# A change to a kernel

A Trainium2 kernel in Tile. Each change is traced through the code before it is run; then its result is given, and at the end why.

## The inputs

From the reference program:

~~~python
D_MODEL = 2048
BATCH = 1
SEQ = 256
DEPTH = 1
DEC_BATCH = 1
DEC_SEQ = 32
PAST_LEN = 128
CHUNK = 64
CONV_WIDTH = 3
D_CONV = D_MODEL
N_CONV_GROUPS = 32
N_RET_HEADS = 8
RET_DK = D_MODEL // 16
RET_DV = D_MODEL // 8
D_RET_QK = N_RET_HEADS * RET_DK
D_RET_V = N_RET_HEADS * RET_DV
D_BRANCH = D_MODEL
ROPE_BASE = 10000.0
EPS = 1e-6
IN_SIZES = (D_CONV, D_CONV, D_CONV, D_CONV, D_RET_QK, D_RET_QK, D_RET_V, D_RET_V, D_MODEL, D_MODEL)
D_IN_TOTAL = sum(IN_SIZES)
SPLIT_POINTS = tuple(int(s) for s in np.cumsum(IN_SIZES)[:-1])
kernel_name = "hybrid_stream_conv_retention_step"
_drawn_inputs = setup_inputs
def setup_inputs(seed: int = 0) -> dict:
    key = jax.random.key(seed)
    ks = jax.random.split(key, 16)
    f32 = jnp.float32
    nrm = lambda k, shape, s: jax.random.normal(k, shape, f32) * s
    return {
        "x_prompt": nrm(ks[0], (BATCH, SEQ, D_MODEL), 1.0),
        "x_sample": nrm(ks[1], (DEC_BATCH, DEC_SEQ, D_MODEL), 1.0),
        "c_prompt": nrm(ks[2], (BATCH, D_MODEL), 1.0),
        "c_sample": nrm(ks[3], (DEC_BATCH, D_MODEL), 1.0),
        "state_conv": nrm(ks[4], (DEPTH, DEC_BATCH, CONV_WIDTH - 1, D_CONV), 1.0),
        "state_ret": nrm(ks[5], (DEPTH, DEC_BATCH, N_RET_HEADS, RET_DK, RET_DV), 1.0),
        "ada_w": nrm(ks[6], (DEPTH, D_MODEL, 3 * D_MODEL), 0.5 * D_MODEL ** -0.5),
        "ada_b": nrm(ks[7], (DEPTH, 3 * D_MODEL), 0.01),
        "norm_pre": 1.0 + nrm(ks[8], (DEPTH, D_MODEL), 0.02),
        "norm_post": 1.0 + nrm(ks[9], (DEPTH, D_MODEL), 0.02),
        "w_in": nrm(ks[10], (DEPTH, D_MODEL, D_IN_TOTAL), D_MODEL ** -0.5),
        "conv_w": nrm(ks[11], (DEPTH, CONV_WIDTH, D_CONV), CONV_WIDTH ** -0.5),
        "conv_b": nrm(ks[12], (DEPTH, D_CONV), 0.01),
        "w_branch": nrm(ks[13], (DEPTH, 2, D_BRANCH, D_MODEL), D_BRANCH ** -0.5),
        "w_out": nrm(ks[14], (DEPTH, D_MODEL, D_MODEL), D_MODEL ** -0.5),
    }
def setup_inputs(seed=0):
    import zlib
    import numpy as np
    out = dict(_drawn_inputs(seed))
    spreads = {}
    factors = {'norm_post': 8.0, 'conv_b': 8.0}
    for name, (base, spread) in spreads.items():
        noise = np.random.default_rng([zlib.crc32(name.encode()), seed]).standard_normal(out[name].shape)
        drawn = base * np.exp(spread * noise) if base else spread * noise
        out[name] = __import__('jax').numpy.asarray(drawn.astype(out[name].dtype))
    for name, factor in factors.items():
        out[name] = (out[name] * factor).astype(out[name].dtype)
    return out
~~~

## The kernel

This version passes the check below.

~~~python
from contextlib import ExitStack
import numpy as np
import concourse.bass as bass
import concourse.tile as tile
from concourse import mybir
from concourse.masks import make_identity
from concourse._compat import with_exitstack
F32 = mybir.dt.float32
F32R = mybir.dt.float32r
AF = mybir.ActivationFunctionType
ALU = mybir.AluOpType
PSUM = bass.MemoryType.PSUM
P = 128
D = 2048
NK = D // P
TP = 256
TS = 32
T = TP + TS
PAST = 128
CHUNK = 64
NH = 8
DK = 128
DV = 256
EPS = 1e-6
WC = 256
KH = 8
NQ = D // WC
RAW = 4
PARTS = 4
MORE_RAW, MORE_PARTS = 1, 2
PIECE = 1024
GROUPS = ((0, 4), (4, 8), (8, 12), (12, 16))
STEPS = [sum(2 * min(4, b - k) + 1 for k in range(a, b, 4)) for a, b in GROUPS]
R_SC, R_CW, R_CB, R_GP, R_AB = 0, 2, 5, 6, 7
NR = 8
O_B, O_CG, O_U, O_ZC = 0, D, 2 * D, 3 * D
O_Q = 4 * D
O_K = O_Q + NH * DK
O_V = O_K + NH * DK
O_ZR = O_V + NH * DV
O_MA = O_ZR + NH * DV
O_MB = O_MA + D
FIRST = (O_Q, O_K, O_V, O_V + 2 * WC)
PB = dict(v=2, kd=1, pr=1, state=1, qs=1)
FV = 2 * (len(FIRST) - 2)
DC = TP + P + TS
def tables():
    f = np.float32
    pos = np.concatenate([np.arange(TP), PAST + np.arange(TS)]).astype(f)
    inv = (10000.0 ** (-np.arange(0, DK, 2, dtype=f).astype(np.float64) / DK)).astype(f)
    ang = (pos[None, :] * inv[:, None]).astype(f).astype(np.float64)
    cos = np.concatenate([np.cos(ang), np.cos(ang)], 0)
    sin = np.concatenate([-np.sin(ang), np.sin(ang)], 0)
    rope = np.stack([cos, sin], 1).astype(f)
    lg = np.log(1.0 - 2.0 ** (-5.0 - np.arange(NH))).astype(f)
    def dec(n):
        return np.exp((lg.reshape((NH,) + (1,) * np.ndim(n)) * np.asarray(n, f)[None]).astype(np.float64))
    j = np.arange(TP)[:, None]
    i = np.arange(TP)[None, :]
    full = dec(np.abs(j - i)) * (j // CHUNK <= i // CHUNK)
    d = np.zeros((P, NH, DC), f)
    d[:, :, :TP] = full[:, :P, :].transpose(1, 0, 2)
    d[:, :, TP:TP + P] = full[:, P:, P:].transpose(1, 0, 2)
    k = np.arange(TS)
    d[:TS, :, TP + P:] = dec(np.abs(k[:, None] - k[None, :])).transpose(1, 0, 2)
    kd = np.ones((P, NH, 3), f)
    kd[:, :, 0] = dec(TP - 1.0 - np.arange(P)).T
    kd[:, :, 1] = dec(TP - 1.0 - P - np.arange(P)).T
    kd[:TS, :, 2] = dec(TS - 1.0 - k).T
    qd = np.broadcast_to(dec(k + 1.0)[None], (P, NH, TS)).astype(f)
    d, kd = (np.float32(DK ** -0.5) * a for a in (d, kd))
    blk = [float(x) for x in dec(np.float32(TS))]
    return np.ascontiguousarray(rope), d, kd, np.ascontiguousarray(qd), blk
@with_exitstack
def hybrid_step(ctx: ExitStack, tc, x_prompt, x_sample, c_prompt, c_sample, state_conv, state_ret,
                ada_w, ada_b, norm_pre, norm_post, w_in, conv_w, conv_b, w_branch, w_out,
                rope_t, dec_t, kdec_t, qdec_t, blk,
                y_prompt, y_sample, nc_prompt, nr_prompt, nc_sample, nr_sample):
    nc = tc.nc
    V, A, G = nc.vector, nc.scalar, nc.gpsimd
    const = ctx.enter_context(tc.tile_pool(name="const", bufs=1))
    wp = ctx.enter_context(tc.tile_pool(name="wp", bufs=2))
    big = ctx.enter_context(tc.tile_pool(name="big", bufs=1))
    tmp = ctx.enter_context(tc.tile_pool(name="tmp", bufs=2))
    acc = ctx.enter_context(tc.tile_pool(name="acc", bufs=4, space=PSUM))
    aux = ctx.enter_context(tc.tile_pool(name="aux", bufs=4, space=PSUM))
    def aux_tile():
        return aux.tile([P, 512], F32, name="aux", tag="aux")
    def acc_tile():
        return acc.tile([P, 512], F32, name="acc", tag="acc")
    def split(src, hi, lo):
        A.copy(out=hi, in_=src)
        V.tensor_tensor(out=lo, in0=src, in1=hi.bitcast(F32), op=ALU.subtract)
    turn, tails, more, count = [0], [], [], {}
    def buffer(tag, size, dtype, bufs, extra):
        n = count[tag] = count.get(tag, -1) + 1
        pool = more[0] if more and n % (bufs + extra) >= bufs else wp
        return pool.tile([P, size], dtype, name=tag, tag=tag, bufs=bufs if pool is wp else extra)
    def weights(w, k0, n, col, width):
        raw = buffer("raw", KH * WC, F32, RAW, MORE_RAW)
        v = raw[:, :n * width].rearrange("p (k c) -> p k c", k=n)
        nc.sync.dma_start(out=v, in_=w[k0 * P:(k0 + n) * P, col:col + width].rearrange("(k p) c -> p k c", p=P))
        return v
    def split_weights(raw):
        n, width = raw.shape[1:]
        m = min(n, PIECE // width)
        for k in range(0, n, m):
            m = min(m, n - k)
            hi = buffer("whi", PIECE, F32R, PARTS, MORE_PARTS)
            lo = buffer("wlo", PIECE, F32R, PARTS, MORE_PARTS)
            hi, lo = (t[:, :m * width].rearrange("p (k c) -> p k c", k=m) for t in (hi, lo))
            split(raw[:, k:k + m], hi, lo)
            yield k, hi, lo
    def accumulate(ps, hi, lo, f, k0, xh, xl, first, last):
        n = hi.shape[1]
        fs = slice(f * P, (f + 1) * P)
        for k in range(n):
            nc.tensor.matmul(ps, hi[:, k, fs], xh[:, k0 + k, :], start=first and k == 0, stop=False)
            nc.tensor.matmul(ps, hi[:, k, fs], xl[:, k0 + k, :], start=False, stop=False)
        for k in range(n):
            nc.tensor.matmul(ps, lo[:, k, fs], xh[:, k0 + k, :], start=False, stop=last and k == n - 1)
    later = iter(())
    def product(w, col, xh, xl):
        out = [acc_tile(), acc_tile()]
        for half in range(2):
            for k, hi, lo in split_weights(weights(w, half * KH, KH, col, WC)):
                kt = half * KH + k
                for f in range(2):
                    accumulate(out[f][:, :T], hi, lo, f, kt, xh, xl, kt == 0, kt + hi.shape[1] == NK)
            if half == 0 and tails:
                tails.pop(0)()
            turn[0] += 1
            if turn[0] % 2 == 0:
                next(later, None)
        return [o[:, :T] for o in out]
    ident = const.tile([P, P], F32, name="ident")
    make_identity(nc, ident)
    neghalf = const.tile([P, 3], F32, name="neghalf")
    V.memset(neghalf, -0.5)
    ones32 = const.tile([P, P], F32, name="ones32")
    V.memset(ones32, 1.0)
    ones = const.tile([P, P], F32R, name="ones")
    V.tensor_copy(ones, ones32)
    def rstd_of(ss, n, width):
        m = tmp.tile([P, 3], F32, name="ms", tag="ms")
        V.tensor_scalar(out=m[:, :width], in0=ss, scalar1=1.0 / n, scalar2=EPS, op0=ALU.mult, op1=ALU.add)
        r = tmp.tile([P, 3], F32, name="rstd", tag="rstd")
        G.tensor_tensor(out=r[:, :width], in0=m[:, :width], in1=neghalf[:, :width], op=ALU.pow)
        return r
    vecs = const.tile([P, NR, NK], F32, name="vecs")
    hh = big.tile([P, NK, T], F32R, name="hh", tag="hh")
    hl = big.tile([P, NK, T], F32R, name="hl", tag="hl")
    cs = const.tile([P, NK, 12], F32R, name="cs")
    sc = const.tile([P, NK, 2], F32, name="sc")
    early = ExitStack()
    fpool = early.enter_context(tc.tile_pool(name="firsts", bufs=1, side="right", reuse_waits="tile"))
    firsts = fpool.tile([P, 4 * len(FIRST), T], F32, name="firsts")
    rows_of = (P, P, TS)
    with tc.tile_pool(name="start", bufs=1, reuse_waits="tile") as st:
        more.append(st)
        A.preload_act_table(AF.Sigmoid)
        def rows(t, r, v, n):
            nc.sync.dma_start(out=t[r * NK:(r + n) * NK], in_=v.rearrange("(k p) -> k p", p=P))
        crows = st.tile([3 * NK, P], F32, name="crows")
        rows(crows, 0, c_prompt[0], 1)
        rows(crows, 1, c_sample[0], 1)
        rows(crows, 2, ada_b[0, D:2 * D], 1)
        x = st.tile([P, 3, D], F32, name="x")
        nc.sync.dma_start(out=x[:, 0, :], in_=x_prompt[0, 0:P])
        vrows = st.tile([NR * NK, P], F32, name="vrows")
        rows(vrows, R_SC, state_conv[0, 0].rearrange("r d -> (r d)"), 2)
        rows(vrows, R_CW, conv_w[0].rearrange("r d -> (r d)"), 3)
        rows(vrows, R_CB, conv_b[0], 1)
        rows(vrows, R_GP, norm_pre[0], 1)
        rows(vrows, R_AB, ada_b[0, 0:D], 1)
        nc.sync.dma_start(out=x[:, 1, :], in_=x_prompt[0, P:TP])
        nc.sync.dma_start(out=x[:TS, 2, :], in_=x_sample[0])
        vp = aux_tile()
        nc.tensor.transpose(out=vp[:, :3 * NK], in_=crows, identity=ident[:3 * NK, :3 * NK])
        cv = vp[:, :2 * NK].rearrange("p (b k) -> p k b", b=2)
        sg = st.tile([P, NK, 2], F32, name="sg")
        A.activation(sg, cv, AF.Sigmoid)
        V.tensor_tensor(out=sc, in0=cv, in1=sg, op=ALU.mult)
        V.memset(cs.bitcast(F32), 0.0)
        split(sc, cs[:, :, 4:6], cs[:, :, 6:8])
        ab1 = st.tile([P, NK], F32, name="ab1")
        V.tensor_scalar(out=ab1, in0=vp[:, 2 * NK:3 * NK], scalar1=1.0, scalar2=None, op0=ALU.add)
        xT = st.tile([P, NK, T], F32, name="xT")
        def load_x():
            vp = aux_tile()
            nc.tensor.transpose(out=vp[:, :NR * NK], in_=vrows, identity=ident)
            V.tensor_copy(vecs, vp[:, :NR * NK].rearrange("p (r k) -> p r k", r=NR))
        def norm_x():
            ss = st.tile([P, 3], F32, name="ss")
            V.memset(ss, 1.0)
            for g in range(3):
                n = rows_of[g]
                junk = xT.rearrange("p k t -> p (k t)")[:, g * T:g * T + D]
                A.activation(junk[:n], x[:n, g, :], AF.Square, accum_out=ss[:n, g:g + 1])
            rx = rstd_of(ss, D, 3)
            for g in range(3):
                n = rows_of[g]
                V.tensor_scalar(out=x[:n, g, :], in0=x[:n, g, :], scalar1=rx[:n, g:g + 1], scalar2=None, op0=ALU.mult)
        def turn_x(k):
            px = aux_tile()
            for g in range(3):
                n = rows_of[g]
                nc.tensor.transpose(out=px[:, g * P:g * P + n], in_=x[:n, g, k * P:(k + 1) * P], identity=ident[:n, :n])
            (A.copy if k % 2 else V.tensor_copy)(out=xT[:, k, :], in_=px[:, :T])
        def modulation(ka, n):
            pm = aux_tile()
            width = n * P
            step = KH * WC // width
            for part in range(2):
                rows_at = slice(4 - 4 * part, 12 - 4 * part)
                for k0 in range(0, NK, step):
                    for kb, hi, lo in split_weights(weights(ada_w[0], k0, step, (1 - part) * D + ka * P, width)):
                        for k in range(hi.shape[1]):
                            kt = k0 + kb + k
                            for w in (hi, lo):
                                nc.tensor.matmul(pm[:8, :width], cs[:, kt, rows_at], w[:, k, :],
                                                 start=(part == 0 and kt == 0 and w is hi),
                                                 stop=(part == 1 and kt == NK - 1 and w is lo))
                    yield
            ms = st.tile([8, 2 * WC], F32, name="modrow", tag="modrow", bufs=2)
            A.copy(out=ms[:, :width], in_=pm[:8, :width])
            yield
            po = aux_tile()
            for f in range(n):
                nc.tensor.transpose(out=po[:, 8 * f:8 * f + 8], in_=ms[:, f * P:(f + 1) * P], identity=ident[:8, :8])
            mod = st.tile([P, 4, 2, 2], F32, name="mod", tag="mod", bufs=2)
            V.tensor_reduce(out=mod[:, :n], in_=po[:, :8 * n].rearrange("p (f s r b) -> p f s b r", s=2, r=2, b=2),
                            axis=mybir.AxisListType.X, op=ALU.add)
            return mod[:, :n, 0, :], mod[:, :n, 1, :]
        def make_h(k0, k1):
            for ka in range(k0, k1, 4):
                n = min(4, k1 - ka)
                ks = slice(ka, ka + n)
                mul = st.tile([P, 4, 2], F32, name="mul", tag="mul", bufs=2)
                add = st.tile([P, 4, 2], F32, name="add", tag="add", bufs=2)
                scale, shift = yield from modulation(ka, n)
                def each(v):
                    return v.unsqueeze(2).broadcast_to([P, n, 2])
                V.tensor_tensor(out=mul[:, :n], in0=scale, in1=each(ab1[:, ks]), op=ALU.add)
                V.tensor_tensor(out=mul[:, :n], in0=mul[:, :n], in1=each(vecs[:, R_GP, ks]), op=ALU.mult)
                V.tensor_tensor(out=add[:, :n], in0=shift, in1=each(vecs[:, R_AB, ks]), op=ALU.add)
                for f in range(n):
                    kt = ka + f
                    h = st.tile([P, T], F32, name="h", tag="h", bufs=2)
                    for b, cols in ((0, slice(0, TP)), (1, slice(TP, T))):
                        if b:
                            V.tensor_scalar(out=h[:, cols], in0=xT[:, kt, cols], scalar1=mul[:, f, b:b + 1],
                                            scalar2=add[:, f, b:b + 1], op0=ALU.mult, op1=ALU.add)
                        else:
                            A.activation(h[:, cols], xT[:, kt, cols], AF.Identity, scale=mul[:, f, b:b + 1],
                                         bias=add[:, f, b:b + 1])
                    split(h, hh[:, kt, :], hl[:, kt, :])
        def first_products(g):
            k0, k1 = GROUPS[g]
            for c, col in enumerate(FIRST):
                ps = [acc_tile()[:, :T] for f in range(4)]
                for ka in range(k0, k1, 4):
                    n = min(4, k1 - ka)
                    for k, hi, lo in split_weights(weights(w_in[0], ka, n, col, 2 * WC)):
                        for f in range(4):
                            accumulate(ps[f], hi, lo, f, ka + k, hh, hl, ka + k == k0, ka + k + hi.shape[1] == k1)
                    yield
                for f in range(4):
                    sums = firsts[:, 4 * c + f, :]
                    if g == 0:
                        A.copy(out=sums, in_=ps[f])
                    else:
                        V.tensor_tensor(out=sums, in0=ps[f], in1=sums, op=ALU.add)
        h0 = make_h(*GROUPS[0])
        load_x()
        norm_x()
        for k in range(2):
            turn_x(k)
        for _ in range(STEPS[0] - 1):
            next(h0)
        for k in range(2, 6):
            turn_x(k)
        for _ in h0:
            pass
        for k in range(6, NK):
            turn_x(k)
        for g in range(len(GROUPS)):
            nxt = make_h(*GROUPS[g + 1]) if g + 1 < len(GROUPS) else iter(())
            total = 0 if g + 1 == len(GROUPS) else STEPS[g + 1]
            own = len(FIRST) * -(-(GROUPS[g][1] - GROUPS[g][0]) // 4)
            done = 0
            for i, _ in enumerate(first_products(g)):
                while done * (own - 1.5) < (i + 1) * total and next(nxt, 0) is None:
                    done += 1
            for _ in nxt:
                pass
        more.clear()
    ybig = ctx.enter_context(tc.tile_pool(name="ybig", bufs=1, reuse_waits="tile"))
    yh = ybig.tile([P, NK, T], F32R, name="yh", tag="yh")
    yl = ybig.tile([P, NK, T], F32R, name="yl", tag="yl")
    with tc.tile_pool(name="ret", bufs=2, reuse_waits="tile") as rp:
        rope = rp.tile([P, 2, T], F32, name="rope", bufs=1)
        A.dma_start(out=rope, in_=rope_t)
        kdec = rp.tile([P, NH, 3], F32, name="kdec", bufs=1)
        A.dma_start(out=kdec, in_=kdec_t)
        qdec = rp.tile([P, NH, TS], F32, name="qdec", bufs=1)
        A.dma_start(out=qdec, in_=qdec_t)
        def rotate(ps, out):
            sw = rp.tile([P, T], F32, name="sw")
            A.copy(out=sw[0:64], in_=ps[64:128])
            A.copy(out=sw[64:128], in_=ps[0:64])
            V.tensor_tensor(out=out, in0=ps, in1=rope[:, 0, :], op=ALU.mult)
            V.tensor_tensor(out=sw, in0=sw, in1=rope[:, 1, :], op=ALU.mult)
            V.tensor_tensor(out=out, in0=out, in1=sw, op=ALU.add)
            return out
        def turned(col, c, name, hp):
            if hp < 2:
                return [rotate(s, s) for s in (firsts[:, 4 * c + 2 * hp + f, :] for f in range(2))]
            return [rotate(ps, rp.tile([P, T], F32, name=name)) for ps in product(w_in[0], col + hp * WC, hh, hl)]
        def parts(shape, name):
            return [rp.tile(shape, F32R, name=name + p, bufs=PB[name]) for p in ("h", "l")]
        def add_product(ps, a, b, ai, bi, first, last):
            nc.tensor.matmul(ps, a[0][ai], b[0][bi], start=first, stop=False)
            nc.tensor.matmul(ps, a[0][ai], b[1][bi], start=False, stop=False)
            nc.tensor.matmul(ps, a[1][ai], b[0][bi], start=False, stop=last)
        def values(h):
            pv = [firsts[:, 8 + 2 * h + f] for f in range(2)] if h < FV else product(w_in[0], O_V + h * DV, hh, hl)
            va, vb = aux_tile(), aux_tile()
            for f in range(2):
                vt = pv[f]
                if h >= FV:
                    vt = rp.tile([P, T], F32, name="vt")
                    A.copy(out=vt, in_=pv[f])
                for g in range(2):
                    nc.tensor.transpose(out=va[:, g * DV + f * P:g * DV + (f + 1) * P], in_=vt[:, g * P:(g + 1) * P], identity=ident)
                nc.tensor.transpose(out=vb[:TS, f * P:(f + 1) * P], in_=vt[:, TP:T], identity=ident)
            v = parts([P, 3, DV], "v")
            split(va.rearrange("p (g e) -> p g e", g=2), v[0][:, 0:2, :], v[1][:, 0:2, :])
            split(vb[:TS, :DV], v[0][:TS, 2, :], v[1][:TS, 2, :])
            return v
        def gates(h):
            pz = product(w_in[0], O_ZR + h * DV, hh, hl)
            zs = rp.tile([P, 2, T], F32, name="zs", bufs=2)
            for f in range(2):
                A.activation(zs[:, f, :], pz[f][:, :T], AF.Sigmoid)
                V.tensor_tensor(out=zs[:, f, :], in0=pz[f][:, :T], in1=zs[:, f, :], op=ALU.mult)
            return zs
        def attend(h, q, k, v, zs):
            state = rp.tile([P, DV], F32, name="state", bufs=1)
            A.dma_start(out=state, in_=state_ret[0, 0, h])
            state2 = parts([P, DV], "state")
            split(state, *state2)
            dec = rp.tile([P, DC], F32, name="dec", bufs=1)
            A.dma_start(out=dec, in_=dec_t[:, h, :])
            pk = aux_tile()
            for g in range(3):
                n = rows_of[g]
                nc.tensor.transpose(out=pk[:n, g * P:(g + 1) * P], in_=k[:, g * P:g * P + n], identity=ident)
            kd = parts([P, 3, DK], "kd")
            for g in range(3):
                n = rows_of[g]
                src, by = pk[:n, g * P:(g + 1) * P], kdec[:n, h, g:g + 1]
                A.activation(kd[0][:n, g, :], src, AF.Identity, scale=by)
                V.scalar_tensor_tensor(out=kd[1][:n, g, :], in0=src, scalar=by, in1=kd[0][:n, g, :].bitcast(F32),
                                       op0=ALU.mult, op1=ALU.subtract)
            psc = aux_tile()
            nc.tensor.matmul(psc[:, 0:TP], k[:, 0:P], q[:, 0:TP], start=True, stop=True)
            nc.tensor.matmul(psc[:, TP:TP + P], k[:, P:TP], q[:, P:TP], start=True, stop=True)
            nc.tensor.matmul(psc[:TS, TP + P:DC], k[:, TP:T], q[:, TP:T], start=True, stop=True)
            pr = rp.tile([P, DC], F32, name="pr", bufs=1)
            V.tensor_tensor(out=pr[:, :TP + P], in0=psc[:, :TP + P], in1=dec[:, :TP + P], op=ALU.mult)
            V.tensor_tensor(out=pr[:TS, TP + P:], in0=psc[:TS, TP + P:DC], in1=dec[:TS, TP + P:], op=ALU.mult)
            pr2 = parts([P, DC], "pr")
            split(pr[:, :TP + P], pr2[0][:, :TP + P], pr2[1][:, :TP + P])
            split(pr[:TS, TP + P:], pr2[0][:TS, TP + P:], pr2[1][:TS, TP + P:])
            qs = rp.tile([P, TS], F32, name="qs")
            V.tensor_tensor(out=qs, in0=q[:, TP:T], in1=qdec[:, h, :], op=ALU.mult)
            qs2 = parts([P, TS], "qs")
            split(qs, *qs2)
            every, few = slice(None), slice(0, TS)
            pst = aux_tile()
            for g in range(2):
                add_product(pst[:, 0:DV], kd, v, (every, g), (every, g), g == 0, g == 1)
            add_product(pst[:, DV:2 * DV], kd, v, (few, 2), (few, 2), True, True)
            ns = rp.tile([P, 2, DV], F32, name="ns", bufs=1)
            A.copy(out=ns[:, 0, :], in_=pst[:, 0:DV])
            V.scalar_tensor_tensor(out=ns[:, 1, :], in0=state, scalar=blk[h], in1=pst[:, DV:2 * DV],
                                   op0=ALU.mult, op1=ALU.add)
            nc.sync.dma_start(out=nr_prompt[0, 0, h], in_=ns[:, 0, :])
            nc.sync.dma_start(out=nr_sample[0, 0, h], in_=ns[:, 1, :])
            po, ps = aux_tile(), aux_tile()
            add_product(po[:, 0:DV], pr2, v, (every, slice(0, P)), (every, 0), True, True)
            add_product(po[:, DV:2 * DV], pr2, v, (every, slice(P, TP)), (every, 0), True, False)
            add_product(po[:, DV:2 * DV], pr2, v, (every, slice(TP, TP + P)), (every, 1), False, True)
            add_product(ps[:TS, 0:DV], qs2, state2, (every,), (every,), True, False)
            add_product(ps[:TS, 0:DV], pr2, v, (few, slice(TP + P, DC)), (few, 2), False, True)
            so = rp.tile([P, 3], F32, name="so")
            V.memset(so, 1.0)
            on = rp.tile([P, 3, DV], F32, name="on", bufs=1)
            src = (po[:, 0:DV], po[:, DV:2 * DV], ps[:TS, 0:DV])
            for g in range(3):
                n = rows_of[g]
                A.activation(on[:n, g, :], src[g], AF.Square, accum_out=so[:n, g:g + 1])
            ro = rstd_of(so, DV, 3)
            for g in range(3):
                n = rows_of[g]
                V.tensor_scalar(out=on[:n, g, :], in0=src[g], scalar1=ro[:n, g:g + 1], scalar2=None, op0=ALU.mult)
            tails.append(lambda: finish(h, on, zs))
        def finish(h, on, zs):
            for f in range(2):
                py = aux_tile()
                for g in range(3):
                    n = rows_of[g]
                    nc.tensor.transpose(out=py[:, g * P:g * P + n], in_=on[:n, g, f * P:(f + 1) * P], identity=ident[:n, :n])
                y = rp.tile([P, T], F32, name="y")
                V.tensor_tensor(out=y, in0=py[:, :T], in1=zs[:, f, :], op=ALU.mult)
                split(y, yh[:, 2 * h + f, :], yl[:, 2 * h + f, :])
        for hp in range(NH // 2):
            qr = turned(O_Q, 0, "q", hp)
            kr = turned(O_K, 1, "k", hp)
            for f in range(2):
                h = 2 * hp + f
                v = values(h)
                zs = gates(h)
                attend(h, qr[f], kr[f], v, zs)
        tails.pop(0)()
    early.close()
    pbig = ctx.enter_context(tc.tile_pool(name="pbig", bufs=1, reuse_waits="tile"))
    part = pbig.tile([P, NK, T], F32, name="part", tag="part")
    gbc = pbig.tile([P, 2, D], F32, name="gbc", tag="gbc")
    def gate(q):
        cols = slice(q * WC, (q + 1) * WC)
        ga = gbc[:, :, cols]
        for half in range(2):
            for k in range(KH):
                kt = half * KH + k
                if k == 0:
                    raw = weights(ada_w[0], half * KH, KH, 2 * D + q * WC, WC)
                for b in range(2):
                    if kt == 0:
                        V.tensor_scalar(out=ga[:, b], in0=raw[:, k], scalar1=sc[:, kt, b:b + 1], scalar2=None, op0=ALU.mult)
                    else:
                        V.scalar_tensor_tensor(out=ga[:, b], in0=raw[:, k], scalar=sc[:, kt, b:b + 1],
                                               in1=ga[:, b], op0=ALU.mult, op1=ALU.add)
                if k % 4 == 3:
                    yield
        gh = gp.tile([P, 2, WC], F32R, name="gh", tag="gh")
        gl = gp.tile([P, 2, WC], F32R, name="gl", tag="gl")
        split(ga, gh, gl)
        pg = aux_tile()
        nc.tensor.matmul(pg, ones, gh.rearrange("p b c -> p (b c)"), start=True, stop=False)
        nc.tensor.matmul(pg, ones, gl.rearrange("p b c -> p (b c)"), start=False, stop=True)
        br = gp.tile([P, 2, WC], F32, name="br", tag="br")
        A.dma_start(out=br[:, 0, :], in_=ada_b[0:1, 2 * D + q * WC:2 * D + (q + 1) * WC].broadcast_to([P, WC]))
        A.dma_start(out=br[:, 1, :], in_=norm_post[0:1, cols].broadcast_to([P, WC]))
        for b in range(2):
            V.tensor_tensor(out=ga[:, b], in0=pg[:, b * WC:(b + 1) * WC], in1=br[:, 0, :], op=ALU.add)
            V.tensor_tensor(out=ga[:, b], in0=ga[:, b], in1=br[:, 1, :], op=ALU.mult)
        yield
    def gates_all():
        for q in range(NQ):
            yield from gate(q)
    later = gates_all()
    gp = pbig
    with tc.tile_pool(name="mrg", bufs=2, reuse_waits="tile") as mp:
        for q in range(NQ):
            pm = product(w_in[0], O_MB + q * WC, hh, hl)
            sg = []
            for f in range(2):
                s = mp.tile([P, T], F32, name="sgm", bufs=4)
                A.activation(s, pm[f][:, :T], AF.Sigmoid)
                sg.append(s)
            pb = product(w_branch[0, 1], q * WC, yh, yl)
            for f in range(2):
                V.tensor_tensor(out=part[:, 2 * q + f, :], in0=pb[f][:, :T], in1=sg[f], op=ALU.mult)
    ch = ybig.tile([P, NK, T], F32R, name="ch", tag="yh")
    cl = ybig.tile([P, NK, T], F32R, name="cl", tag="yl")
    HG = 2
    S0 = HG + TP
    GW = S0 + HG + TS
    with tc.tile_pool(name="cnv", bufs=2, reuse_waits="tile") as cp:
        last = cp.tile([P, NK, 4], F32, name="last", bufs=1)
        for q in range(NQ):
            pc = product(w_in[0], O_CG + q * WC, hh, hl)
            cg = []
            for f in range(2):
                c = cp.tile([P, T], F32, name="cg")
                A.copy(out=c, in_=pc[f][:, :T])
                cg.append(c)
            pu = product(w_in[0], O_U + q * WC, hh, hl)
            cv = []
            for f in range(2):
                kt = 2 * q + f
                g = cp.tile([P, GW], F32, name="g")
                V.memset(g[:, 0:HG], 0.0)
                V.tensor_copy(g[:, S0:S0 + HG], vecs[:, R_SC:R_SC + 2, kt])
                V.tensor_tensor(out=g[:, HG:S0], in0=pu[f][:, :TP], in1=cg[f][:, :TP], op=ALU.mult)
                V.tensor_tensor(out=g[:, S0 + HG:], in0=pu[f][:, TP:T], in1=cg[f][:, TP:], op=ALU.mult)
                V.tensor_copy(last[:, kt, 0:2], g[:, S0 - 2:S0])
                V.tensor_copy(last[:, kt, 2:4], g[:, GW - 2:GW])
                o = cp.tile([P, GW], F32, name="o")
                n = GW - 2
                V.tensor_scalar(out=o[:, :n], in0=g[:, 0:n], scalar1=vecs[:, R_CW, kt:kt + 1],
                                scalar2=vecs[:, R_CB, kt:kt + 1], op0=ALU.mult, op1=ALU.add)
                for j in (1, 2):
                    V.scalar_tensor_tensor(out=o[:, :n], in0=g[:, j:j + n], scalar=vecs[:, R_CW + j, kt:kt + 1],
                                           in1=o[:, :n], op0=ALU.mult, op1=ALU.add)
                cv.append(o)
            pz = product(w_in[0], O_ZC + q * WC, hh, hl)
            zz = []
            for f in range(2):
                z = cp.tile([P, T], F32, name="z")
                A.activation(z, pz[f][:, :T], AF.Sigmoid)
                V.tensor_tensor(out=z, in0=pz[f][:, :T], in1=z, op=ALU.mult)
                V.tensor_tensor(out=z[:, :TP], in0=z[:, :TP], in1=cv[f][:, :TP], op=ALU.mult)
                V.tensor_tensor(out=z[:, TP:], in0=z[:, TP:], in1=cv[f][:, S0:S0 + TS], op=ALU.mult)
                zz.append(z)
            pb = product(w_in[0], O_B + q * WC, hh, hl)
            for f in range(2):
                V.tensor_tensor(out=zz[f], in0=pb[f][:, :T], in1=zz[f], op=ALU.mult)
                split(zz[f], ch[:, 2 * q + f, :], cl[:, 2 * q + f, :])
        lr = cp.tile([4, D], F32, name="lr", bufs=1)
        for b in range(4):
            pl = aux_tile()
            for k in range(4):
                nc.tensor.transpose(out=pl[:4, k * P:(k + 1) * P], in_=last[:, 4 * b + k, :], identity=ident)
            V.tensor_copy(lr[:, b * 512:(b + 1) * 512], pl[:4, :])
        A.dma_start(out=nc_prompt[0, 0], in_=lr[0:2])
        A.dma_start(out=nc_sample[0, 0], in_=lr[2:4])
    for _ in later:
        pass
    with tc.tile_pool(name="sgp", bufs=1, reuse_waits="tile") as sp:
        sig = sp.tile([P, NK, T], F32, name="sig")
        for q in range(NQ):
            pm = product(w_in[0], O_MA + q * WC, hh, hl)
            for f in range(2):
                A.activation(sig[:, 2 * q + f, :], pm[f][:, :T], AF.Sigmoid)
        mh = big.tile([P, NK, T], F32R, name="mh", tag="hh")
        ml = big.tile([P, NK, T], F32R, name="ml", tag="hl")
        for q in range(NQ):
            pb = product(w_branch[0, 0], q * WC, ch, cl)
            for f in range(2):
                kt = 2 * q + f
                V.tensor_tensor(out=sig[:, kt, :], in0=pb[f][:, :T], in1=sig[:, kt, :], op=ALU.mult)
                V.tensor_tensor(out=sig[:, kt, :], in0=part[:, kt, :], in1=sig[:, kt, :], op=ALU.add)
                split(sig[:, kt, :], mh[:, kt, :], ml[:, kt, :])
    with tc.tile_pool(name="fin", bufs=2, reuse_waits="tile") as fp:
        so = fp.tile([P, 3, NQ], F32, name="so", bufs=1)
        V.memset(so, 1.0)
        x01 = ybig.tile([P, 2, D], F32, name="x01", tag="yh")
        t01 = pbig.tile([P, 2, D], F32, name="t01", tag="part")
        xt2 = ybig.tile([P, 2, D], F32, name="xt2", tag="yl")
        xs = (x01[:, 0, :], x01[:, 1, :], xt2[:, 0, :])
        ts = (t01[:, 0, :], t01[:, 1, :], xt2[:, 1, :])
        A.dma_start(out=x01, in_=x_prompt[0].rearrange("(g p) d -> p g d", p=P))
        A.dma_start(out=xs[2][:TS], in_=x_sample[0])
        for q in range(NQ):
            cols = slice(q * WC, (q + 1) * WC)
            pm = product(w_out[0], q * WC, mh, ml)
            pa, pb = aux_tile(), aux_tile()
            for f in range(2):
                o = fp.tile([P, T], F32, name="of")
                A.copy(out=o, in_=pm[f][:, :T])
                for g in range(2):
                    nc.tensor.transpose(out=pa[:, g * WC + f * P:g * WC + (f + 1) * P], in_=o[:, g * P:(g + 1) * P], identity=ident)
                nc.tensor.transpose(out=pb[:TS, f * P:(f + 1) * P], in_=o[:, TP:T], identity=ident)
            src = (pa[:, 0:WC], pa[:, WC:2 * WC], pb[:TS, 0:WC])
            for g in range(3):
                n = rows_of[g]
                A.activation(ts[g][:n, cols], src[g], AF.Square, accum_out=so[:n, g, q:q + 1])
            if q == NQ - 2:
                sm = fp.tile([P, 3], F32, name="sm", bufs=1)
                V.tensor_reduce(out=sm, in_=so[:, :, :NQ - 1], axis=mybir.AxisListType.X, op=ALU.add)
                V.tensor_scalar(out=sm, in0=sm, scalar1=1.0 / D, scalar2=EPS, op0=ALU.mult, op1=ALU.add)
            if q == NQ - 1:
                V.scalar_tensor_tensor(out=sm, in0=so[:, :, q], scalar=1.0 / D, in1=sm, op0=ALU.mult, op1=ALU.add)
                rr = fp.tile([P, 3], F32, name="rr", bufs=1)
                G.tensor_tensor(out=rr, in0=sm, in1=neghalf, op=ALU.pow)
            for g in range(3):
                n = rows_of[g]
                V.tensor_tensor(out=ts[g][:n, cols], in0=src[g], in1=gbc[:n, 0 if g < 2 else 1, cols], op=ALU.mult)
        outs = (y_prompt[0, 0:P], y_prompt[0, P:TP], y_sample[0])
        W = D // 4
        for g, p, w in ((0, 0, 2), (0, 2, 2), (1, 0, 2), (1, 2, 2), (2, 0, 4)):
            n = rows_of[g]
            c = slice(p * W, (p + w) * W)
            V.scalar_tensor_tensor(out=xs[g][:n, c], in0=ts[g][:n, c], scalar=rr[:n, g:g + 1], in1=xs[g][:n, c],
                                   op0=ALU.mult, op1=ALU.add)
            (nc.sync if p % 2 else A).dma_start(out=outs[g][:, c], in_=xs[g][:n, c])
_INS = ["x_prompt", "x_sample", "c_prompt", "c_sample", "state_conv", "state_ret", "ada_w", "ada_b", "norm_pre",
        "norm_post", "w_in", "conv_w", "conv_b", "w_branch", "w_out"]
_OUTS = [((1, TP, D), "float32"), ((1, TS, D), "float32"), ((1, 1, 2, D), "float32"),
         ((1, 1, NH, DK, DV), "float32"), ((1, 1, 2, D), "float32"), ((1, 1, NH, DK, DV), "float32")]
def kernel(**inputs):
    import concourse.bacc as _bacc
    from concourse.bass_utils import run_bass_kernel_spmd as _run
    nc = _bacc.Bacc("TRN2", target_bir_lowering=False, num_devices=1)
    arrays, args = {}, []
    *consts, blk = tables()
    named = [(n, np.ascontiguousarray(inputs[n])) for n in _INS]
    named += list(zip(["rope_t", "dec_t", "kdec_t", "qdec_t"], consts))
    for name, a in named:
        arrays[f"in_{name}_dram"] = a
        args.append(nc.dram_tensor(f"in_{name}_dram", a.shape, mybir.dt.from_np(a.dtype), kind="ExternalInput").ap())
    args.append(blk)
    for i, (shape, dtype) in enumerate(_OUTS):
        dt = mybir.dt.from_np(np.dtype(dtype))
        args.append(nc.dram_tensor(f"out_{i}_dram", shape, dt, kind="ExternalOutput").ap())
    with tile.TileContext(nc) as tc:
        hybrid_step(tc, *args)
    r = _run(nc, [arrays], core_ids=[0])
    return tuple(r.results[0][f"out_{i}_dram"] for i in range(len(_OUTS)))
~~~

## The check

Each version is built for the chip and then run in the instruction-level simulator with its race detector on. The run must end, and the outputs must be finite and agree with the reference within bounds. A version can fail by a data race, a semaphore race, a deadlock, NaN or inf, wrong values, a read of memory that it has not written, or a refusal by the build. The simulator fills memory that was never written with NaN and refuses most reads of bytes that still belong to an earlier tile. Tile gives a tile its slot at its first write; tiles of one tag take their slots in the order in which the code first writes them, while other ready work may be reordered; a deadlock over slots is found when the kernel is built.

## Change 1, to the kernel above

~~~diff
--- before.py
+++ after.py
@@ -91,7 +91,7 @@
     def split(src, hi, lo):
         A.copy(out=hi, in_=src)
         V.tensor_tensor(out=lo, in0=src, in1=hi.bitcast(F32), op=ALU.subtract)
-    turn, tails, more, count = [0], [], [], {}
+    turn, more, count = [0], [], {}
     def buffer(tag, size, dtype, bufs, extra):
         n = count[tag] = count.get(tag, -1) + 1
         pool = more[0] if more and n % (bufs + extra) >= bufs else wp
@@ -120,6 +120,12 @@
         for k in range(n):
             nc.tensor.matmul(ps, lo[:, k, fs], xh[:, k0 + k, :], start=False, stop=last and k == n - 1)
     later = iter(())
+    side = []
+    def step():
+        while side:
+            if next(side[0], 0) is None:
+                return
+            side.pop(0)
     def product(w, col, xh, xl):
         out = [acc_tile(), acc_tile()]
         for half in range(2):
@@ -127,8 +133,7 @@
                 kt = half * KH + k
                 for f in range(2):
                     accumulate(out[f][:, :T], hi, lo, f, kt, xh, xl, kt == 0, kt + hi.shape[1] == NK)
-            if half == 0 and tails:
-                tails.pop(0)()
+                    step()
             turn[0] += 1
             if turn[0] % 2 == 0:
                 next(later, None)
@@ -324,20 +329,12 @@
             nc.tensor.matmul(ps, a[0][ai], b[1][bi], start=False, stop=False)
             nc.tensor.matmul(ps, a[1][ai], b[0][bi], start=False, stop=last)
         def values(h):
-            pv = [firsts[:, 8 + 2 * h + f] for f in range(2)] if h < FV else product(w_in[0], O_V + h * DV, hh, hl)
-            va, vb = aux_tile(), aux_tile()
-            for f in range(2):
-                vt = pv[f]
-                if h >= FV:
-                    vt = rp.tile([P, T], F32, name="vt")
-                    A.copy(out=vt, in_=pv[f])
-                for g in range(2):
-                    nc.tensor.transpose(out=va[:, g * DV + f * P:g * DV + (f + 1) * P], in_=vt[:, g * P:(g + 1) * P], identity=ident)
-                nc.tensor.transpose(out=vb[:TS, f * P:(f + 1) * P], in_=vt[:, TP:T], identity=ident)
-            v = parts([P, 3, DV], "v")
-            split(va.rearrange("p (g e) -> p g e", g=2), v[0][:, 0:2, :], v[1][:, 0:2, :])
-            split(vb[:TS, :DV], v[0][:TS, 2, :], v[1][:TS, 2, :])
-            return v
+            if h < FV:
+                return [firsts[:, 8 + 2 * h + f] for f in range(2)]
+            vt = rp.tile([P, 2, T], F32, name="vt", bufs=1)
+            for f, pv in enumerate(product(w_in[0], O_V + h * DV, hh, hl)):
+                A.copy(out=vt[:, f, :], in_=pv)
+            return [vt[:, f, :] for f in range(2)]
         def gates(h):
             pz = product(w_in[0], O_ZR + h * DV, hh, hl)
             zs = rp.tile([P, 2, T], F32, name="zs", bufs=2)
@@ -345,7 +342,7 @@
                 A.activation(zs[:, f, :], pz[f][:, :T], AF.Sigmoid)
                 V.tensor_tensor(out=zs[:, f, :], in0=pz[f][:, :T], in1=zs[:, f, :], op=ALU.mult)
             return zs
-        def attend(h, q, k, v, zs):
+        def attend(h, q, k, vt, zs):
             state = rp.tile([P, DV], F32, name="state", bufs=1)
             A.dma_start(out=state, in_=state_ret[0, 0, h])
             state2 = parts([P, DV], "state")
@@ -363,6 +360,16 @@
                 A.activation(kd[0][:n, g, :], src, AF.Identity, scale=by)
                 V.scalar_tensor_tensor(out=kd[1][:n, g, :], in0=src, scalar=by, in1=kd[0][:n, g, :].bitcast(F32),
                                        op0=ALU.mult, op1=ALU.subtract)
+            yield
+            va, vb = aux_tile(), aux_tile()
+            for f in range(2):
+                for g in range(2):
+                    nc.tensor.transpose(out=va[:, g * DV + f * P:g * DV + (f + 1) * P], in_=vt[f][:, g * P:(g + 1) * P], identity=ident)
+                nc.tensor.transpose(out=vb[:TS, f * P:(f + 1) * P], in_=vt[f][:, TP:T], identity=ident)
+            v = parts([P, 3, DV], "v")
+            split(va.rearrange("p (g e) -> p g e", g=2), v[0][:, 0:2, :], v[1][:, 0:2, :])
+            split(vb[:TS, :DV], v[0][:TS, 2, :], v[1][:TS, 2, :])
+            yield
             psc = aux_tile()
             nc.tensor.matmul(psc[:, 0:TP], k[:, 0:P], q[:, 0:TP], start=True, stop=True)
             nc.tensor.matmul(psc[:, TP:TP + P], k[:, P:TP], q[:, P:TP], start=True, stop=True)
@@ -377,6 +384,7 @@
             V.tensor_tensor(out=qs, in0=q[:, TP:T], in1=qdec[:, h, :], op=ALU.mult)
             qs2 = parts([P, TS], "qs")
             split(qs, *qs2)
+            yield
             every, few = slice(None), slice(0, TS)
             pst = aux_tile()
             for g in range(2):
@@ -388,6 +396,7 @@
                                    op0=ALU.mult, op1=ALU.add)
             nc.sync.dma_start(out=nr_prompt[0, 0, h], in_=ns[:, 0, :])
             nc.sync.dma_start(out=nr_sample[0, 0, h], in_=ns[:, 1, :])
+            yield
             po, ps = aux_tile(), aux_tile()
             add_product(po[:, 0:DV], pr2, v, (every, slice(0, P)), (every, 0), True, True)
             add_product(po[:, DV:2 * DV], pr2, v, (every, slice(P, TP)), (every, 0), True, False)
@@ -405,8 +414,8 @@
             for g in range(3):
                 n = rows_of[g]
                 V.tensor_scalar(out=on[:n, g, :], in0=src[g], scalar1=ro[:n, g:g + 1], scalar2=None, op0=ALU.mult)
-            tails.append(lambda: finish(h, on, zs))
-        def finish(h, on, zs):
+            for _ in range(3):
+                yield
             for f in range(2):
                 py = aux_tile()
                 for g in range(3):
@@ -422,8 +431,12 @@
                 h = 2 * hp + f
                 v = values(h)
                 zs = gates(h)
-                attend(h, qr[f], kr[f], v, zs)
-        tails.pop(0)()
+                while len(side) > 1:
+                    step()
+                side.append(attend(h, qr[f], kr[f], v, zs))
+        beside = product(w_in[0], O_MB, hh, hl)
+        while side:
+            step()
     early.close()
     pbig = ctx.enter_context(tc.tile_pool(name="pbig", bufs=1, reuse_waits="tile"))
     part = pbig.tile([P, NK, T], F32, name="part", tag="part")
@@ -464,7 +477,7 @@
     gp = pbig
     with tc.tile_pool(name="mrg", bufs=2, reuse_waits="tile") as mp:
         for q in range(NQ):
-            pm = product(w_in[0], O_MB + q * WC, hh, hl)
+            pm = beside if q == 0 else product(w_in[0], O_MB + q * WC, hh, hl)
             sg = []
             for f in range(2):
                 s = mp.tile([P, T], F32, name="sgm", bufs=4)
~~~

### Trace

**Step 1. The hunks in order.**
- `tails` leaves the state line; `turn`, `more`, `count` remain.
- New list `side` and function `step()`, which advances the first generator by one piece.
- `product` calls `step()` after each `accumulate`. The removed call ran `tails` once, after half 0.
- `values(h)` now returns unturned views: `firsts` slices for h < FV, else slices of one `vt` tile `[P, 2, T]`, `bufs=1`.
- `attend` becomes a generator taking `vt`. The transposes into `va`, `vb` and the split into `v` move inside it (tags aux, vh, vl).
- The former `finish` body becomes its last piece, after three bare yields.
- The head loop appends a generator. `beside` takes the product for `O_MB`, q = 0, before the `ret` pool closes, and the merge loop uses it at q = 0.

**Step 2. Names.** Does any use of `tails` survive? Its uses were in `product`, in `attend` and after the head loop, and all three are in removed lines. `step = KH * WC // width` inside `modulation` is local to that function, so the new `step` is not shadowed in `product`. `side="right"` is only a keyword argument. The old `finish` used `on`, `zs`, `h`, which are now locals or parameters of `attend`, so no late binding to a loop variable is possible.

**Step 3. How many pieces and how many steps.** Width 256 gives `m = min(8, 1024 // 256) = 4`, so there are two pieces per half, two halves and two values of f: 8 calls of `step()` per product. In `attend` the yields come after kd (1), v (2), qs (3), ns (4), and three after `on` (5, 6, 7). The eighth `next` runs the last piece, exhausts the generator, returns 0 and pops it. One product therefore completes exactly one head. A yield gives None and `step` returns, so one call never runs two pieces of one head.

**Step 4. Head loop by hand.** Question: can a later tile be first written before an unissued reader of the same slot?
- h = 0: `gates(0)` runs with `side` empty, then A0 is appended.
- h = 1: `values` issues no product; `gates(1)` makes 8 steps and A0 ends. A1 is appended.
- h = 2, 3: the same pattern. After h = 3, `side` holds A3 alone.
- hp = 2: the Q product makes 8 steps and A3 ends; then the `q` tiles are written by `rotate`, then the K product and `k`.
- h = 4: two products with `side` empty, then A4.
- h = 5: `values(5)` runs the product, so A4 ends, and only afterwards does `A.copy(out=vt[:, f, :], in_=pv)` run. A5 is appended.
- hp = 3: the Q product ends A5 before either new `q` tile is written.
- h = 6 and 7 repeat 4 and 5; A7 is appended.
- `beside = product(...)` makes 8 steps and ends A7. Both `while` loops find nothing to do.

**Step 5. Slots of one tag.** With that schedule:
- `vt` has one slot. Head 4's transposes are in piece 2 of A4, all issued before the h = 5 copy. Its bytes are 2 × 288 × 4 = 2304 against two slots of 1152 before, so there is no growth.
- `q` and `k` have two slots each, filled by heads 4 and 5. A5's reads, down to `qs` in piece 3, are issued before heads 6 and 7 write.
- `zs` has two slots. `zs(h+1)` is written after the product that ended A_h, so at most one earlier copy is alive.
- `on`, `state`, `kd`, `pr`, `ns` and `dec` are single. Heads never overlap in `side`, and `on` of head h is read in piece 8, before head h+1 writes it in its own piece 5.

No first write depends on a release whose reader comes later in the code, so no slot cycle is formed.

**Step 6. PSUM.** `acc` takes 4 banks and `aux` 4, the full 8. A piece is now issued between two accumulates of an open group. Could its `start=True` clear that group's bits? The Trainium skill's PSUM page says `first_mm` clears bits only in the bank holding its output. Every attend tile comes from `aux_tile()`, a full bank `[P, 512]` F32, while the open groups are in `acc`. No yield falls between the matmuls of one attend group: pst's two groups lie whole in piece 4, and po and ps lie whole in piece 5. Inside po, the second half's start clears bits of a first half that is already complete and is only read afterwards.

The aux ring: piece 1 takes pk, piece 2 takes va and vb, piece 3 psc, piece 4 pst, piece 5 po and ps, piece 8 two py. Each is evacuated within its own piece, so no aux tile stays live over a yield. At most two are needed together.

**Step 7. Values transposes.** For h < 4, `vt[f]` is `firsts[:, 8 + 2 * h + f]`, shape [P, T]; for h = 3 the rows are 14 and 15, within 16. In-place rotation touches rows 0 to 7 only. For h ≥ 4, `vt[:, f, :]` is [P, T], fully written by the copies. `va` columns g·256 + f·128 cover all 512, and `vb[:TS, :256]` is filled by f = 0, 1. The splits read just those ranges. The matmuls read `v[0][:TS, 2, :]` only through `(few, 2)`. Nothing unwritten is read.

**Step 8. Lifetime of `firsts`.** `early.close()` comes after the head loop. The last reader, A3, is issued during the hp = 2 Q product, well before it. ScalarE, VectorE and TensorE accesses are operands Tile sees, so the waits on reused space include them.

**Step 9. `beside` across pool closings.** Its two tiles are in `acc`, a pool open for the whole kernel. Its operands `hh` and `hl` live in `big`. While it waits for the sigmoid, `product(w_branch[0, 1], 0, ...)` takes the other two slots, as the former order also needed. The `sgm` writes may wait for `ret` memory, but A7 needs no `acc` slot, so no loop arises. The next MB product needs slots freed by those sigmoids, which were issued earlier. The yh and yl rows 14 and 15 come from A7's last piece, issued before the w_branch product.

**Step 10. `later`.** During `beside`, `later` is still `iter(())`, so one `next` of the gate generator may be lost. Afterwards 15 merge and 32 convolution products give 47 calls, against 8 × 5 = 40 yields. Any remainder would be drained by `for _ in later`. `gbc` is read only in the final block, so its values are complete. The `raw` held across a gate yield sees one other product between calls, which takes two raws of four slots, the same spacing as before.

**Step 11. Neighbours on engines.** The moved copies and splits keep their data operands visible. PSUM is read by ScalarE and VectorE only; GpSimd's `pow` works on SBUF tiles. Writes of F32R parts go to SBUF. No operand changes memory kind, and no explicit semaphore exists to be orphaned.

**Step 12. Weighing.** No fault was found. The riskiest new access is the single-slot `vt` rewritten for h = 5, 6, 7. It is closed by the 8 calls of `step()` inside `values`' own product, which precede the copy, against the 8 pieces of `attend`. The arithmetic is unchanged. The forecast is a pass, with the remaining doubt in how the builder orders the longer interleaving.

Verdict before the run: it passes the check (chance of passing: 90 in 100).

### Result

The version passed the check. It also gave the right result on a Trainium2 chip.

## Why change 1 passed

A near version was refused by the build:

~~~text
ValueError: Not enough space for pool "ret" with 51.40625 kb per partition, max_allocated=0 in MemoryType.SB. There was 50.8125 kb per partition left
  Pool allocated at kernel.py:306
  line 623, in kernel: hybrid_step(tc, *args)
~~~

From that version to this one:

~~~diff
--- before.py
+++ after.py
@@ -332,5 +332,5 @@
             if h < FV:
                 return [firsts[:, 8 + 2 * h + f] for f in range(2)]
-            vt = rp.tile([P, 2, T], F32, name="vt")
+            vt = rp.tile([P, 2, T], F32, name="vt", bufs=1)
             for f, pv in enumerate(product(w_in[0], O_V + h * DV, hh, hl)):
                 A.copy(out=vt[:, f, :], in_=pv)
~~~

The easiest place to break was `vt`. Moving the transposes into `attend` makes the value columns outlive `values`, so `vt` becomes `[P, 2, T]`: 2 × 288 × 4 = 2304 bytes per slot. The near version left `bufs` out, so the tag took the `ret` pool's two slots, 4608 bytes. The message gives 51.40625 kb needed against 50.8125 kb left, 608 bytes over. `bufs=1` removes 2304 bytes, leaving 49.15625 kb by computation. The one 2304-byte slot costs what the two 1152-byte slots of `vt` cost before the change.

One slot is safe because the previous user is always finished in code order. A product calls `step()` 2 halves × 2 pieces × 2 values of f = 8 times, and `attend` has 8 pieces. A4 and A6 end in the products inside `values(5)` and `values(7)`, and A5 ends in the Q product of hp = 3. Each ends before the next `A.copy(out=vt[:, f, :], in_=pv)`. The space limit comes from the message; the order comes from the code.

The trace in hindsight. The forecast was right. Step 5 decided it, with the 2304-byte count and the slot order of `vt`, resting on steps 3 and 4.
Step 12 is partly false. It says of h = 5, 6, 7 that the rewrite is closed by "the 8 calls of `step()` inside `values`' own product". For h = 6 the reader A5 has already ended in hp = 3's Q product, as step 4 states, and `side` is empty during that `values` product.
Step 10 overstates that `gbc` is read only in the final block: `gate` itself reads it through `ga`. Its conclusion stands, since the 47 calls against 40 yields, with `for _ in later` for any remainder, issue those writes before the final block.
The other counts hold on recount: 8 pieces, 8 calls, 8 PSUM banks, 47 calls against 40 yields. The run settles the doubt about the builder's ordering, and the chip run gave the right result.

To carry over. When an operand is made to live longer by delaying its readers into a generator, recompute its pool bytes as slot size times `bufs`, and count generator pieces against step calls to show that the last reader is issued before the slot's next first write.
